# A change to a kernel

A Trainium2 kernel in raw Bass. Each change is traced through the code before it is run; then its result is given, and at the end why.

## The inputs

From the reference program:

~~~python
D_MODEL = 1024
BATCH = 1
SEQ = 256
DEPTH = 2
N_META = 16
LEAD = 128
PAD = LEAD - N_META
Q_BLOCK = 128
CHUNK = 64
EPS = 1e-6
NEG_INF = -1e30
MLA_HEADS = 8
MLA_Q_LORA = 256
MLA_KV_LORA = 128
MLA_NOPE = 64
MLA_ROPE = 32
MLA_V = 64
MLA_QK = MLA_NOPE + MLA_ROPE
MLA_VW = MLA_HEADS * MLA_V
ROPE_THETA = 10000.0
GLA_HEADS = 4
GLA_DK = 64
GLA_DV = 128
GLA_KW = GLA_HEADS * GLA_DK
GLA_VW = GLA_HEADS * GLA_DV
GLA_GATE_RANK = 16
GLA_GATE_NORM = 16.0
HGRN_HEADS = 4
HGRN_DK = 128
HGRN_DV = 128
HGRN_KW = HGRN_HEADS * HGRN_DK
HGRN_VW = HGRN_HEADS * HGRN_DV
N_BRANCH = 3
IN_SPLITS = (MLA_Q_LORA, MLA_KV_LORA, MLA_ROPE, GLA_KW, GLA_KW, GLA_VW, GLA_GATE_RANK, GLA_VW, HGRN_KW, HGRN_KW, HGRN_VW, HGRN_VW, N_BRANCH * D_MODEL)
IN_COLS = sum(IN_SPLITS)
D_FF = 2816
N_EXPERTS = 8
TOP_K = 2
D_EXPERT = 3584
MOE_BLOCK = 128
N_DENSE = (DEPTH + 1) // 2
N_MOE = DEPTH // 2
kernel_name = 'hybrid_mla_gla_hgrn2_moe_block'
~~~

The reference program's inputs, by name, type and shape:

~~~text
x: float32 [1, 256, 1024]
meta_tokens: float32 [16, 1024]
attn_norm: float32 [2, 1024]
w_in: float32 [2, 1024, 7088]
mla_cq_norm: float32 [2, 256]
w_mla_uq: float32 [2, 256, 768]
mla_ckv_norm: float32 [2, 128]
w_mla_ukv: float32 [2, 128, 1024]
mla_q_norm: float32 [2, 96]
mla_k_norm: float32 [2, 96]
w_gla_g2: float32 [2, 16, 256]
b_gla_g: float32 [2, 256]
gla_o_norm: float32 [2, 128]
hgrn_lower_bounds: float32 [2, 512]
hgrn_o_norm: float32 [2, 128]
w_mla_o: float32 [2, 512, 1024]
w_gla_o: float32 [2, 512, 1024]
w_hgrn_o: float32 [2, 512, 1024]
w_out: float32 [2, 1024, 1024]
ffn_norm: float32 [2, 1024]
w_ff_gate: float32 [1, 1024, 2816]
w_ff_up: float32 [1, 1024, 2816]
w_ff_down: float32 [1, 2816, 1024]
w_router: float32 [1, 1024, 8]
b_router: float32 [1, 8]
w_exp_gate: float32 [1, 8, 1024, 3584]
w_exp_up: float32 [1, 8, 1024, 3584]
w_exp_down: float32 [1, 8, 3584, 1024]
~~~

## The kernel

This version passes the check below. Parts that the changes do not touch are left out, as marked.

~~~python
from contextlib import ExitStack
import concourse.bass as bass
import numpy as np
from concourse import mybir
F32, F32R, I32 = mybir.dt.float32, mybir.dt.float32r, mybir.dt.int32
ALU = mybir.AluOpType
ACT = mybir.ActivationFunctionType
AX = mybir.AxisListType
P = 128
D = 1024
KD = D // P
META = 16
SEQ = 256
T = META + SEQ
DEPTH = 2
EPS = 1e-6
NEG = -1e30
GUARD = 40.0
HEADS, NOPE, ROPE, VDIM = 8, 64, 32, 64
QK = NOPE + ROPE
CH = 64
NCH = 5
LP = NCH * CH
OFF = CH - META
GLA_DK = 64
FF = 2816
NF = FF // P
NE = 8
DE = 3584
SWAP = np.roll(np.arange(ROPE), ROPE // 2)
COL = dict(dq=0, dkv=256, kr=384, gq=416, gk=672, gv=928, gd=1440, r=1456,
           hq=1968, hf=2480, hi=2992, hg=3504, gate=4016)
BLOCKS = ((0, META), (META, P), (META + P, P))
RAW, HI, LOOK, LOOK_LO = 6, 4, 3, 2
MRAW = 14
TWO = 2
SLOTS = MRAW // TWO
AHEAD = 2
ROWS = 32
N_T = 3
HALVES = (2, 3)
CAPS = tuple(ROWS * n for n in HALVES)
CAP = ROWS * N_T
PAIR_CAP = sum(CAPS)
FIRST_T = (0, HALVES[0])
TILES = sum(HALVES)
NQ = P // ROWS
MAX_PAIRS = 8
DQ = D // NQ
STRIPS = ((0, 1024), (1024, 1024), (2048, 1024), (3072, 512))
WIDE = STRIPS[:-1]
BOTH = 2
HALF_P = P // 2
N_DN = DE // P // 2
def expert_order():
    order, ends = [], []
    for s in range(len(WIDE)):
        for which in range(2):
            order += [(s, which, kt) for kt in range(0, KD, 2)]
            ends.append(len(order) - 1)
    order += [(len(WIDE), BOTH, kt) for kt in range(0, KD, 2)]
    ends += [len(order) - 1] * 2
    return order, ends[0::2], ends[1::2]
GATE_UP, GATE_END, UP_END = expert_order()
GU = len(GATE_UP)
ITEM = GU + N_DN
PAIR = 2 * ITEM
SCATTER_AT = 8
GATHER_AT = 12
TURNED_AT = 16
LOOP_SLOT = 16
MORE = (-1, 64, 128, 192, 1e9), (0, 64, 96, 160, 224)
FEW = (1, 1, 1, 1, 0), (1, -1, 1, 1, 1)
MANY = (0, 0, 0, 0, 0), (0, 1, 0, 0, 0)
STEPS = len(FEW[0])
def h_block(f):
    s = min(f // 8, len(WIDE))
    return s, f - 8 * s
def turned_at(s, t, j, tiles):
    return STRIPS[s][0] * tiles // NQ + (t * (4 if s == len(WIDE) else 8) + j) * ROWS
def hidden_row(b):
    s, j = h_block(b)
    if s < len(WIDE):
        q, f = divmod(np.arange(P), ROWS)
        return STRIPS[s][0] + DQ * q + ROWS * j + f
    back, p = divmod(np.arange(P), HALF_P)
    q, f = divmod(p, ROWS)
    return STRIPS[s][0] + DQ * q + P * (1 - back) + ROWS * j + f
PCOL = {}
def param_columns():
    at = 0
    for name, n in (("attn", 8), ("ffn", 8), ("cq", 2), ("ckv", 1), ("qn", 1), ("kn", 1), ("bg", 2),
                    ("glao", 1), ("hgrno", 1), ("lb", 4)):
        PCOL[name] = at
        at += n
    return at
NPAR = param_columns()
def chunk_cols(c):
    if c == 0:
        return slice(OFF, CH), slice(0, META)
    return slice(c * CH, (c + 1) * CH), slice(META + (c - 1) * CH, META + c * CH)
def live(layer, kind):
    return slice(META if layer == DEPTH - 1 and kind in ("gate", "r", "hg", "wo", "wout") else 0, T)
def asks(layer):
    return META if layer == DEPTH - 1 else 0
def layer_jobs(layer):
    def run(kind, *which):
        return [(kind, i) for i in which]
# ... lines 109 to 118 left out
def ff_jobs(layer):
    jobs = []
    for f in range(NF):
        jobs += [("fg", f), ("fu", f)]
    jobs += [("fd", 3 * m + j) for m in range(8) for j in range(3)]
    return [(layer, k, i) for k, i in jobs]
def tile_shape(kind, i):
    if kind == "wo":
        return 4, 256
    if kind == "fd":
        return min(8, NF - 8 * (i % 3)), P
    return KD, P
# ... lines 131 to 157 left out
def mla_steps(layer):
    out = [("ss", 0), ("vm", 0)]
    for h in range(0, HEADS, 2):
        for s in ("qk", "nrm", "sc", "rc", "pt"):
            out += [(s, h), (s, h + 1)]
        out += [("pv", h + 1)]
    return [(layer, s, i) for s, i in out + [("ot", t) for t in range(4)]]
def la_steps(layer, unit):
    if unit == 0:
        at = [("gz", 0, 3), ("scan", 0, 5), ("mul1", 0, 10), ("mul2", 0, 12), ("mul3", 0, 14)]
        vt = 20
    else:
        at = [("pre", 0, 5), ("scan", 0, 6), ("mul1", 0, 9), ("mul2", 0, 11), ("mul3", 0, 12)]
# ... lines 171 to 180 left out
LATE = dict(ss=(0, 1), vm=(1, 0), qk=(0, 1), nrm=(0, 1), sc=(2, 1), rc=(1, 0), pt=(1, 1), pv=(0, 1),
# ... lines 182 to 191 left out
        at = 2 * (g0 + kinds.index(("gd", 0))) + 2
# ... lines 193 to 202 left out
        for unit, first in enumerate((("gd", 0), ("f", 0), ("f", 2))):
# ... lines 204 to 210 left out
        for engine, late in zip(shares, (0, *LATE.get(s[1], (0, 0)))):
            shares[engine].setdefault(slot + late, []).append(s)
    return jobs, shares
def bass_hybrid_trunk(nc, A, out):
    jobs, shares = build_schedule()
    NG = len(jobs)
# ... lines 217 to 228 left out
    def J(layer, kind, i):
        return of_job[place[(layer, kind, i)]]
    def takes(part, s):
        return s[1] in part and (s[1] != "kt" or part is PE_PART or (part is ACT_PART) == (s[0] % 3 == 1))
    PE_PART = {"ss", "vm", "qk", "nrm", "sc", "pt", "pv", "gz", "vt", "kt", "ds", "a", "o", "n"}
    ACT_PART = {"ss", "vm", "qk", "nrm", "sc", "rc", "pt", "ot", "gz", "pre", "scan", "mul1", "mul2", "vt", "kt",
                "o"}
    DVE_PART = {"ss", "qk", "ks", "nrm", "sc", "rc", "pt", "pv", "ot", "gz", "scan", "mul1", "mul2", "mul3", "kt",
# ... lines 237 to 239 left out
    MLA_NAMES = {"ss", "vm", "qk", "ks", "nrm", "sc", "rc", "pt", "pv", "ot"}
    for e, (engine, have) in enumerate(zip(shares, (PE_PART, ACT_PART, DVE_PART))):
# ... lines 242 to 246 left out
    def N(where, name, i, engine):
        return number[(where, name, i)][("pe", "act", "dve").index(engine)]
    ORDER = {1: 0, 2: 1, 0: 2}
    def mixed_by(layer, b, m):
        return 16 * layer + 8 * (ORDER[b] - 1) + m + 1
    def heads_of(unit):
        return 4 if unit % 3 == 0 else 2
    with ExitStack() as ctx:
        def sb(name, shape, dt=F32, c=ctx):
            return c.enter_context(nc.sbuf_tensor(name, shape, dt))
        def sem(name):
            return ctx.enter_context(nc.semaphore(name))
        bank = [ctx.enter_context(nc.psum_tensor(f"bank{i}", [P, 512], F32)) for i in range(8)]
# ... lines 260 to 262 left out
        C = sb("C", [P, A["consts"].shape[1]])
# ... lines 264 to 270 left out
        def gate_of(b, m):
            return (O[:, m // 4, m % 4, :], mixed[:, m, :], gt[:, m, :])[b]
        cc = {}
        at = 0
# ... lines 275 to 285 left out
        UH = sb("UH", [P, KD, T], F32R, mix)
        UL = sb("UL", [P, KD, T], F32R, mix)
        ez = sb("ez", [P, 2, T], c=mix)
        tok = ExitStack()
        OH = sb("OH", [P, 4, T], F32R, tok)
        OL = sb("OL", [P, 4, T], F32R, tok)
        Q, K, G, B, X, QE, KE = (sb(n, [P, 2, LP], c=tok) for n in ("Q", "K", "G", "B", "X", "QE", "KE"))
# ... lines 293 to 295 left out
        VT = sb("VT", [P, 4, T], c=tok)
        V = sb("V", [P, 2, 512], c=tok)
        V0 = sb("V0", [P, 512], c=tok)
        KLT = sb("KLT", [P, 4, 256], c=tok)
        S = sb("S", [P, 4, 4, P], c=tok)
        AT = sb("AT", [P, 2, 3 * P], c=tok)
        AT_RT = sb("AT_RT", [P, 2, T], c=tok)
        turn = AT_RT[CH:P]
        ob = sb("ob", [P, 2, 384], c=tok)
        rl = sb("rl", [P, 2, 8], c=tok)
        O = sb("O", [P, 2, 4, T], c=tok)
# ... lines 307 to 323 left out
        OT = sb("OT", [P, 4, T], c=tok)
        tok.close()
        dense = ExitStack()
        HH = sb("HH", [P, NF, T], F32R, dense)
        HL = sb("HL", [P, NF, T], F32R, dense)
        XH = sb("XH", [P, KD, T], F32R, dense)
        XL = sb("XL", [P, KD, T], F32R, dense)
        dense.close()
        mix.close()
        turned_hs = sb("turned_hs", [P, DE * CAP // P])
        xt = sb("xt", [P, TILES, KD, ROWS])
        utok = sb("utok", [P, 2, D])
        acc = sb("acc", [P, 2, D])
        sg = sb("sg", [P, N_T * DQ])
        hs = sb("hs", [P, N_T * DQ])
        ysb = sb("ysb", [P, TILES, DQ])
        turned_w = sb("turned_w", [P, TILES, SEQ])
# ... lines 341 to 358 left out
        MC = sb("MC", [P, A["moe_consts"].shape[1]])
        mc = {}
        at = 0
# ... lines 362 to 365 left out
        slot_rows = nc.dram_tensor("slot_rows", (P, 8), F32, kind="Internal").ap()
# ... lines 367 to 390 left out
        u_whole, u_hi, u_split = sem("u_whole"), sem("u_hi"), sem("u_split")
        utok_made, acc_loaded = sem("utok_made"), sem("acc_loaded")
        logits_ready, router_diff, router_exp = sem("logits_ready"), sem("router_diff"), sem("router_exp")
        chosen, ranked, items_ready = sem("chosen"), sem("ranked"), sem("items_ready")
        count_ready, ranks_read = sem("count_ready"), sem("ranks_read")
        w_made, slots_made, slots_stored, slots_landed = (
            sem("w_made"), sem("slots_made"), sem("slots_stored"), sem("slots_landed"))
        sel_made, sel_moved, sel_begun = sem("sel_made"), sem("sel_moved"), sem("sel_begun")
        turned_w_made, row_moved, both_made = sem("turned_w_made"), sem("row_moved"), sem("both_made")
        scattered, added, last_scattered, last_added = (
            sem("scattered"), sem("added"), sem("last_scattered"), sem("last_added"))
        x_gathered, x_front, x_back = sem("x_gathered"), sem("x_front"), sem("x_back")
        chunk_done, sg_made, h_made, h_turned = sem("chunk_done"), sem("sg_made"), sem("h_made"), sem("h_turned")
        y_made = sem("y_made")
        out_stored = sem("out_stored")
        class Steps:
            def __init__(self, eng, s):
                self.eng, self.s, self.n = eng, s, 0
            def __call__(self, ins):
                ins.then_inc(self.s, 1)
                self.n += 1
            def wait(self):
                self.eng.wait_ge(self.s, self.n)
        def drained(eng, o):
            eng.wait_ge(bank_free[o % 2], o // 2 + 1)
        def tile_source(layer, kind, i):
            r, c = tile_shape(kind, i)
            return A["w_dense"][place[(layer, kind, i)], :, 0:r * c].rearrange("p (r c) -> p r c", r=r), (r, c)
        def expert_chunk(e, k):
            return A["w_exp"][bass.ds(e, 1), k // TWO, :, :].rearrange("o p c -> (o p) c")
# ... lines 421 to 432 left out
        def squares_of_act(phase, m):
            return KD * phase - KD // 2 + m + 1 if phase else m // 2 + 1
# ... lines 435 to 440 left out
        def _(sp):
            def load_chunk(e, k):
                slot = k // TWO % SLOTS
                sp.dma_start(chunk[slot][:], expert_chunk(e, k)).then_inc(mlanded[slot], 16)
            def first_chunks(g):
                last_wo = J(DEPTH - 1, "wo", 3)
                if g == NG - AHEAD - 1:
                    sp.wait_ge(stream_done, last_wo["part"] + last_wo["parts"])
                    sp.wait_ge(mix_done, 16 * DEPTH)
                    sp.dma_start(MC[:], A["moe_consts"]).then_inc(moe_const, 16)
                if NG - AHEAD - 1 <= g < NG - 1:
                    load_chunk(0, TWO * (g - (NG - AHEAD - 1)))
            for n in range(KD // 2):
                sp.dma_start(hT[:, 2 * n:2 * n + 2, :], A["tokens"][:, 2 * n:2 * n + 2, :]).then_inc(x_landed[n], 16)
            sp.dma_start(par[:], A["params"]).then_inc(par_landed, 16)
            for g, (layer, kind, i) in enumerate(jobs):
                if g == 2:
                    sp.dma_start(C[:, 2 * P:], A["consts"][:, 2 * P:]).then_inc(const_landed, 16)
                if layer == DEPTH - 1 and kind == "r" and i == 0:
                    sp.dma_start(wr[:], A["w_router"][0].rearrange("(k p) e -> p k e", p=P)).then_inc(router_landed, 16)
                    sp.dma_start(brb[:], A["b_router"][0:1, :].broadcast_to([P, NE])).then_inc(router_landed, 16)
                if kind == "gk" and i == 0:
                    if layer:
                        drained(sp, J(layer, "dq", 0)["out"] - 1)
                        drained(sp, J(layer, "dq", 0)["out"] - 2)
                    sp.dma_start(wuq[:], A["w_uq"][layer]).then_inc(small_landed, 16)
                    sp.dma_start(wukv[:], A["w_ukv"][layer]).then_inc(small_landed, 16)
                    sp.dma_start(wg2[:], A["w_gla_g2"][layer]).then_inc(small_landed, 16)
                if g >= RAW:
                    sp.wait_ge(stream_done, of_job[g - RAW]["part"] + of_job[g - RAW]["parts"])
                src, (r, c) = tile_source(layer, kind, i)
                sp.dma_start(raw[g % RAW][:, 0:r * c].rearrange("p (r c) -> p r c", r=r), src).then_inc(landed[g % RAW], 16)
                first_chunks(g)
            for k in range(TWO * AHEAD, MRAW, TWO):
                load_chunk(0, k)
            for k in range(MRAW, ITEM, TWO):
                sp.wait_ge(chunk_done, k - MRAW + TWO)
                load_chunk(0, k)
            sp.wait_ge(items_ready, 1)
            sp.wait_ge(count_ready, 2)
            n_before = sp.value_load(nit_i[0:1, 1:2], min_val=0, max_val=MAX_PAIRS - 1)
            with nc.Fori(0, n_before, engines=bass.OrderedEngineSet([sp.engine]), hint_back_edge=True) as i:
                e = sp.value_load(it_i[0:1, bass.ds(i * 2 + 1, 1)], min_val=0, max_val=NE - 1)
                for k in range(0, ITEM, TWO):
                    sp.wait_ge(chunk_done, i * PAIR + (ITEM + k - MRAW + TWO))
                    load_chunk(e, k)
                e = sp.value_load(it_i[0:1, bass.ds(i * 2 + 2, 1)], min_val=0, max_val=NE - 1)
                for k in range(0, ITEM, TWO):
                    sp.wait_ge(chunk_done, i * PAIR + (PAIR + k - MRAW + TWO))
                    load_chunk(e, k)
            e = sp.value_load(it_i[0:1, bass.ds(n_before * 2 + 1, 1)], min_val=0, max_val=NE - 1)
            for k in range(0, ITEM, TWO):
                sp.wait_ge(chunk_done, n_before * PAIR + (ITEM + k - MRAW + TWO))
                load_chunk(e, k)
            for b in range(2):
                sp.wait_ge(last_added, b + 1)
                sp.dma_start(out[0, b * P:(b + 1) * P, :], acc[:, b, :]).then_inc(out_stored, 16)
            sp.wait_ge(out_stored, 32)
        @block.gpsimd
        def _(pool):
            for g, (layer, kind, i) in enumerate(jobs):
                if g in squares_at and squares_at[g][1]:
                    phase, m = squares_at[g]
                    pool.wait_ge(norm_sq, squares_of_act(phase, m))
                    if m > 1:
                        pool.wait_ge(sq_added, (KD - 2) * (phase - 1) + m - 1)
                    pool.tensor_tensor(gt[:, 0, :], gt[:, 0, :], gt[:, m, :], ALU.add).then_inc(sq_added, 1)
                if kind == "wo" and ORDER[i // 4] == 1:
                    for half in range(2):
                        b, m = i // 4, 2 * (i % 4) + half
                        o = J(layer, kind, i)["out"] + half
                        drained(pool, o)
                        drained(pool, J(layer, "wo", 4 + i % 4)["out"] + half)
                        c = live(layer, kind)
                        pool.tensor_tensor(mixed[:, m, c], mixed[:, m, c], gate_of(b, m)[:, c], ALU.add).then_inc(mix_done, 1)
            pool.wait_ge(norm_r, len(norm_before) + 2)
            pool.memset(ysb[:], 0.0).then_inc(y_made, 1)
            pool.memset(turned_w[:], 0.0).then_inc(turned_w_made, 1)
            pool.wait_ge(slots_made, 1)
            pool.wait_ge(w_made, 1)
            pool.dma_start(slot_rows, slot_w[:].rearrange("p w n b -> p (w n b)")).then_inc(slots_stored, 16)
            pool.wait_ge(slots_stored, 16)
            pool.dma_start(token_slots[:].rearrange("p q w n b -> p (q w n b)"),
                           slot_rows.rearrange("(o q) c -> o (q c)", o=1).broadcast_to([P, 8 * P])
                           ).then_inc(slots_landed, 16)
        @block.scalar
        def _(act):
            st = Steps(act, act_step)
            A_ = nc.scalar.activation
            def split_hi(g):
                layer, kind, i = jobs[g]
                n = tile_source(layer, kind, i)[1]
                n = n[0] * n[1]
                act.wait_ge(landed[g % RAW], 16 * (g // RAW + 1))
                if g >= HI:
                    act.wait_ge(stream_done, of_job[g - HI]["part"] + of_job[g - HI]["parts"])
                A_(hi[g % HI][:, 0:n], raw[g % RAW][:, 0:n], ACT.Copy).then_inc(hi_made, 1)
            def square(phase, m):
                if phase == 0:
                    act.wait_ge(x_landed[m // 2], 16)
                else:
                    drained(act, norm_after[phase] + m)
                A_(gt[:, m, :], hT[:, m, :], ACT.Square).then_inc(norm_sq, 1)
            def raw_hi(m):
                drained(act, norm_after[1] + m)
                A_(XH[:, m, :], hT[:, m, :], ACT.Copy,
                   scale=par[:, 0, PCOL["ffn"] + m:PCOL["ffn"] + m + 1]).then_inc(x_hi, 1)
            def root(phase):
                act.wait_ge(norm_sum, phase + 1)
                st(A_(rr[:], bank[2][:, 0:T], ACT.Ln, bias=eps[:, 0:1], scale=1.0 / D))
                st.wait()
                A_(rr[:], rr[:], ACT.Exp, scale=-0.5).then_inc(norm_r, 1)
            def norm(phase):
                if phase:
                    square(phase, KD - 1)
                root(phase)
                for k in range(KD):
                    act.wait_ge(u_whole, KD * whole_before[phase] + k + 1)
                    A_(UH[:, k, :], mixed[:, k, :], ACT.Copy).then_inc(u_hi, 1)
            def sigmoid(x, ps, made, read):
                A_(x, ps, ACT.Relu, bias=guard[:, 0:1]).then_inc(read[0], 1)
                act.wait_ge(*read)
                st(A_(x, x, ACT.Exp, bias=guard[:, 0:1], scale=-1.0))
                st.wait()
                st(A_(x, x, ACT.Ln, bias=1.0))
                st.wait()
                A_(x, x, ACT.Exp, scale=-1.0).then_inc(made, 1)
            def evacuate(g):
# ... lines 569 to 581 left out
                elif kind == "gq":
                    A_(Q[:, i, OFF:LP], ps, ACT.Copy, scale=GLA_DK ** -0.5).then_inc(free, 1)
                elif kind == "gd":
                    st(A_(gdT[:], ps[0:16], ACT.Copy))
                    A_(kr_sq, ps[NOPE:QK], ACT.Square).then_inc(kr_read, 1)
                elif kind == "v":
                    A_(VT[:, i if i < 4 else (i - 4) % 2, :], ps, ACT.Copy).then_inc(free, 1)
                elif kind == "f":
                    sigmoid(X[:, i % 2, OFF:LP], ps, f_sig, (free, o // 2 + 1))
# ... lines 591 to 605 left out
            def mixture_hi(g):
                layer, kind, i = jobs[g]
                if kind == "wo" and ORDER[i // 4] == 2:
                    for m in (2 * i, 2 * i + 1):
                        act.wait_ge(mix_done, mixed_by(layer, 0, m))
                        c = live(layer, kind)
                        A_(UH[:, m, c], mixed[:, m, c], ACT.Copy).then_inc(mixed_hi, 1)
            def mla(layer, name, i):
                p = i % 2
# ... lines 615 to 622 left out
                elif name == "vm":
                    st(A_(vtok[:, 0, :], bank[4][:], ACT.Copy))
                    st(A_(vtok[:, 1, :], bank[5][:], ACT.Copy))
                    st(A_(rope_sum[:, 0:T], bank[3][:, 0:T], ACT.Copy))
                    A_(vtok[:, 2, :], bank[2][:], ACT.Copy).then_inc(mla_act, 1)
                elif name == "qk":
                    if i >= 2:
# ... lines 630 to 664 left out
                elif name == "pt":
                    A_(ptf[:, p, :], Mb[:, 0:384], ACT.Copy).then_inc(mla_act, 1)
                elif name == "ot":
                    act.wait_ge(mla_dve, N(layer, "pv", 2 * i + 1, "dve"))
                    act.wait_ge(stream_done, J(layer, "wo", 11)["part"] + 2)
                    A_(OH[:, i, asks(layer):], OT[:, i, asks(layer):], ACT.Copy).then_inc(mla_act, 1)
            def la(unit, name, i):
                scale = 1.0 / 16 if unit % 3 == 0 else 1.0
                layer = unit // 3
                L = bank[6 + i % 2]
# ... lines 675 to 697 left out
                elif name == "vt":
                    act.wait_ge(la_psum, N(unit, name, i, "pe"))
                    w = heads_of(unit) * P
                    if i == 0:
                        A_(V0[:, 0:w], L[:, 0:w], ACT.Copy).then_inc(la_act, 1)
                    else:
                        A_(V[:, i - 1, 0:w], L[:, 0:w], ACT.Copy).then_inc(la_act, 1)
                elif name == "kt":
                    act.wait_ge(la_psum, N(unit, name, i, "pe"))
                    if i == 0:
                        st(A_(KLT[0:META, 0, :], L[0:META, 0:256], ACT.Copy))
                        st(A_(KLT[0:CH, 1, :], L[0:CH, 256:512], ACT.Copy))
                        A_(KLT[CH:P, 2, :], L[CH:P, 256:512], ACT.Copy).then_inc(la_act, 1)
                    else:
                        A_(KLT[0:CH, 3, :], L[0:CH, 0:256], ACT.Copy).then_inc(la_act, 1)
                elif name == "o":
                    act.wait_ge(la_psum, N(unit, name, i, "pe"))
# ... lines 715 to 770 left out
            for half in range(2):
                act.wait_ge(turned_h, half + 1)
                A_(acc[:, 0, half * 512:(half + 1) * 512], bank[2 + half][:], ACT.Copy).then_inc(acc_loaded, 1)
            act.sem_inc(sg_made, 1)
            act.wait_ge(x_gathered, 1)
            A_(xt[:, 0:HALVES[0], 0:4, :], bank[4][:, 0:4 * CAPS[0]].rearrange("p (k t r) -> p t k r", k=4, r=ROWS),
               ACT.Copy).then_inc(x_front, 1)
            for half in range(2):
                act.wait_ge(turned_h, half + 3)
                A_(acc[:, 1, half * 512:(half + 1) * 512], bank[6 + half][:], ACT.Copy).then_inc(acc_loaded, 1)
            act.wait_ge(count_ready, 2)
            n_pairs = act.value_load(nit_i[0:1, 0:1], min_val=1, max_val=MAX_PAIRS)
            act.preload_act_table_set("silu_and_others")
            with nc.Fori(0, n_pairs, engines=bass.OrderedEngineSet([act.engine]), hint_back_edge=True) as i:
                for h, tiles in enumerate(HALVES):
                    t0 = FIRST_T[h]
                    for k in range(ITEM):
                        if h == 0 and k in (GATHER_AT, GU):
# ... lines 789 to 791 left out
                            A_(xt[:, a:b, 0:4, :], bank[6][:, 0:4 * ROWS * (b - a)].rearrange(
                                "p (k t r) -> p t k r", k=4, r=ROWS), ACT.Copy).then_inc(x_front, 1)
                        if k in GATE_END:
                            s_ = GATE_END.index(k)
                            n, p0 = (HALF_P, HALF_P) if s_ == len(WIDE) else (P, 0)
                            act.wait_ge(chunk_done, i * PAIR + (h * ITEM + k + 1))
                            act.wait_ge(h_made, i * (2 * len(STRIPS)) + (h * len(STRIPS) + s_ + 1))
                            ins = A_(sg[p0:P, 0:2 * DQ], bank[0][0:n, 0:2 * DQ], ACT.Silu)
                            if tiles == 3:
                                ins = A_(sg[p0:P, 2 * DQ:3 * DQ], bank[1][0:n, 0:DQ], ACT.Silu)
                            ins.then_inc(sg_made, 1)
                        if k == ITEM - 1:
                            act.wait_ge(chunk_done, i * PAIR + (h * ITEM + ITEM))
                            act.wait_ge(scattered, i + 1)
                            for t in range(tiles):
                                ins = A_(ysb[:, t0 + t, :], bank[4 + t // 2][:, t % 2 * DQ:(t % 2 + 1) * DQ], ACT.Copy)
                            ins.then_inc(y_made, 1)
        @block.vector
        def _(dve):
            st = Steps(dve, dve_step)
            E = nc.vector
            TT, TS, STT, CP = E.tensor_tensor, E.tensor_scalar, E.scalar_tensor_tensor, E.tensor_copy
            def split_lo(g):
                layer, kind, i = jobs[g]
                n = tile_source(layer, kind, i)[1]
                n = n[0] * n[1]
                dve.wait_ge(hi_made, g + 1)
                TT(lo[g % RAW][:, 0:n], raw[g % RAW][:, 0:n], hi[g % HI][:, 0:n].bitcast(F32),
                   ALU.subtract).then_inc(lo_made, 1)
            def norm(phase, gain):
                dve.wait_ge(norm_r, phase + 1)
                for k in range(KD + 2):
                    if k < KD:
                        STT(mixed[:, k, :], hT[:, k, :], gain[:, k:k + 1], rr[:], ALU.mult, ALU.mult).then_inc(u_whole, 1)
                    if k >= 2:
                        m = k - 2
                        dve.wait_ge(u_hi, KD * whole_before[phase] + m + 1)
                        TT(UL[:, m, :], mixed[:, m, :], UH[:, m, :].bitcast(F32), ALU.subtract).then_inc(u_ready, 1)
            def polish(roots):
                for r, a, x, n in roots:
                    st(STT(a, r, -0.5 / n, r, ALU.mult, ALU.mult))
                st.wait()
                for r, a, x, n in roots:
                    st(STT(a, x, EPS * n, a, ALU.add, ALU.mult))
                st.wait()
                for r, a, x, n in roots:
                    st(STT(r, a, 1.5, r, ALU.add, ALU.mult))
                st.wait()
            def zero_pads():
                for t in (Q, K, G):
                    st(E.memset(t[:, :, 0:OFF], 0.0))
                st(E.memset(AT[:], 0.0))
                st(E.memset(KLT[:], 0.0))
                st(E.memset(ptm[:], 0.0))
                st(E.memset(rl[:], 0.0))
                st(E.memset(ob[:, :, 256:384], 0.0))
                st(E.memset(pr[:, :, 416:416 + P], 0.0))
# ... lines 849 to 926 left out
            def raw_lo(m):
                dve.wait_ge(x_hi, m + 1)
                STT(XL[:, m, :], hT[:, m, :], par[:, 0, PCOL["ffn"] + m:PCOL["ffn"] + m + 1],
                    XH[:, m, :].bitcast(F32), ALU.mult, ALU.subtract).then_inc(x_ready, 1)
# ... lines 931 to 1045 left out
            def la(unit, name, i):
                layer, u = divmod(unit, 3)
                L = bank[6 + i % 2]
# ... lines 1049 to 1195 left out
            R = lambda n: rt[:, n, :, :]
# ... lines 1197 to 1200 left out
            def pick_first(which, values, eq, sel):
                st(E.tensor_reduce(top[:, :, which:which + 1], values, AX.X, ALU.max))
                st.wait()
                st(TT(eq, values, top[:, :, which:which + 1].broadcast_to([P, 2, NE]), ALU.is_equal))
                st.wait()
                for b in range(2):
                    st(E.tensor_tensor_scan(tmp[:, b, :], eq[:, b, :], eq[:, b, :], 0.0, ALU.add, ALU.bypass))
                st.wait()
                st(STT(sel, tmp, 1.0, eq, ALU.is_equal, ALU.mult))
                st.wait()
# ... lines 1211 to 1278 left out
            st.wait()
            TS(it_i[:], first, float(NE - 1), None, ALU.min).then_inc(items_ready, 1)
            st(TT(start, end, nb, ALU.subtract))
            st(TS(moved, surplus, float(PAIR_CAP), float(-CAPS[0]), ALU.mult, ALU.add))
# ... lines 1283 to 1327 left out
            with nc.Fori(0, n_pairs, engines=bass.OrderedEngineSet([dve.engine]), hint_back_edge=True) as i:
                for h, tiles in enumerate(HALVES):
                    for k in range(ITEM):
                        if h == 0 and k == SCATTER_AT:
                            dve.wait_ge(x_gathered, i * 4 + 2)
                            for n in range(2):
# ... lines 1334 to 1338 left out
                                ins.then_inc(sel_begun, 1)
                                dve.wait_ge(sel_begun, i * 2 + (n + 1))
                                for b in range(2):
                                    ins = STT(sel[1 - n][:, b, :], iota[:, 0:w], slot[:, 1, b:b + 1], sel_one[:, b, 0:w],
                                              ALU.is_equal, ALU.add)
                                ins.then_inc(sel_made, 1)
                                dve.wait_ge(sel_made, i * 2 + (n + 2))
                            dve.wait_ge(added, i + 1)
                            dve.wait_ge(scattered, i + 1)
                            for q in range(NQ):
                                a = acc[:, :, q * DQ:(q + 1) * DQ]
                                ins = TT(a, a, bank[4 + q][:].rearrange("p (b c) -> p b c", b=2), ALU.add)
                            ins.then_inc(added, 1)
                        if h == 0 and k in (GATHER_AT, GU):
                            n = int(k == GU)
                            dve.wait_ge(x_gathered, i * 4 + (2 * n + 4))
                            a, b = (FIRST_T[1], TILES) if n == 0 else (0, FIRST_T[1])
                            CP(xt[:, a:b, 4:8, :], bank[7][:, 0:4 * ROWS * (b - a)].rearrange(
                                "p (k t r) -> p t k r", k=4, r=ROWS)).then_inc(x_back, 1)
                        if h == 1 and k == 2:
                            dve.wait_ge(slots_landed, 16)
                            dve.wait_ge(scattered, i + 1)
                            TS(row_of[:, 0:TILES], row_of[:, 0:TILES], float(PAIR_CAP), None, ALU.add).then_inc(row_moved, 1)
                            dve.wait_ge(row_moved, i + 1)
                            for t in range(TILES):
# ... lines 1364 to 1368 left out
                            dve.wait_ge(both_made, i + 1)
                            TT(turned_w[:], both_w[:, :, 0, :], both_w[:, :, 1, :], ALU.add).then_inc(turned_w_made, 1)
                        if k in UP_END:
                            s_ = UP_END.index(k)
                            w = tiles * STRIPS[s_][1] // NQ
                            done = 2 * len(STRIPS)
                            dve.wait_ge(sg_made, i * done + (h * len(STRIPS) + s_ + 2))
                            dve.wait_ge(chunk_done, i * PAIR + (h * ITEM + k + 1))
                            dve.wait_ge(h_turned, i * done + (h * len(STRIPS) + s_ + 1))
                            if s_ < len(WIDE):
                                ins = TT(hs[:, 0:2 * DQ], sg[:, 0:2 * DQ], bank[2][:, 0:2 * DQ], ALU.mult)
                                if tiles == 3:
                                    ins = TT(hs[:, 2 * DQ:3 * DQ], sg[:, 2 * DQ:3 * DQ], bank[3][:, 0:DQ], ALU.mult)
                            else:
                                for n in range(2):
                                    to = hs[HALF_P * (1 - n):HALF_P * (2 - n), 0:w].rearrange("p (t c) -> p t c", t=tiles)
                                    g_ = sg[HALF_P:P, 0:tiles * DQ].rearrange("p (t n c) -> p t n c", t=tiles, n=2)[:, :, n, :]
                                    for t0, t1, b_ in ((0, 2, 0), (2, 3, 1))[:tiles - 1]:
                                        up = bank[b_][HALF_P:P, 0:(t1 - t0) * DQ].rearrange("p (t n c) -> p t n c",
                                                                                            t=t1 - t0, n=2)[:, :, n, :]
                                        ins = TT(to[:, t0:t1, :], g_[:, t0:t1, :], up, ALU.mult)
                            ins.then_inc(h_made, 1)
                            dve.wait_ge(h_made, i * done + (h * len(STRIPS) + s_ + 2))
                            at = turned_at(s_, 0, 0, tiles)
                            E.transpose(turned_hs[:, at:at + w], hs[:, 0:w]).then_inc(h_turned, 1)
            dve.wait_ge(added, n_pairs + 1)
            for b in range(2):
                dve.wait_ge(last_scattered, b + 1)
                for q in range(NQ):
                    a = acc[:, b, q * DQ:(q + 1) * DQ]
                    ins = TT(a, a, bank[4 * b + q][:, b * DQ:(b + 1) * DQ], ALU.add)
                ins.then_inc(last_added, 1)
        @block.tensor
        def _(pe):
            MM, TR = pe.matmul, pe.transpose
            def norm(phase):
                for k in range(1, KD, 2) if phase == 0 else (KD - 2, KD - 1):
                    ins = sum_squares(phase, k)
                ins.then_inc(norm_sum, 1)
            def sum_squares(phase, m):
                if phase and m < KD - 1:
                    pe.wait_ge(sq_added, (KD - 2) * phase)
                    return MM(bank[2][:, 0:T], ones, gt[:, 0, :], start=True, stop=False)
                if phase == 0:
                    pe.wait_ge(pair_added, m // 2 + 1)
                else:
                    pe.wait_ge(norm_sq, squares_of_act(phase, m))
                return MM(bank[2][:, 0:T], ones, gt[:, m, :], start=phase == 0 and m == 1, stop=m == KD - 1)
            def product(ps, g, k, row, xh_, xl_, first, last, c0=0):
                h, l = hi[g % HI][:, c0:c0 + P], lo[g % RAW][:, c0:c0 + P]
                MM(ps, h, xh_, start=first, stop=False)
                MM(ps, h, xl_, start=False, stop=False)
                return MM(ps, l, xh_, start=False, stop=last)
# ... lines 1422 to 1465 left out
            def mla(layer, name, i):
# ... lines 1467 to 1493 left out
                elif name == "nrm":
# ... lines 1495 to 1497 left out
                    M = Ma if p else Mb
# ... lines 1499 to 1532 left out
            def la(unit, name, i):
                layer, u = divmod(unit, 3)
                L = bank[6 + i % 2]
# ... lines 1536 to 1615 left out
            def keep_busy(n):
                for _ in range(n):
                    MM(bank[3][:, 0:T], ez[:, 0, 0:P], ez[:, 0, :], start=True, stop=True)
# ... lines 1619 to 1624 left out
            def logits(k):
                pe.wait_ge(u_whole, KD * whole_before[len(norm_before) + 1] + k + 1)
                for b in range(2):
                    ins = MM(bank[4 + b][:, 0:NE], mixed[:, k, META + b * P:META + (b + 1) * P], wr[:, k, :],
                             start=k == 0, stop=k == KD - 1)
                return ins
# ... lines 1631 to 1658 left out
            logits(7).then_inc(logits_ready, 1)
            def turn_tokens(src, first, b, done):
                for half in range(2):
                    for k in range(4):
                        ins = TR(bank[first + half][:, k * P:(k + 1) * P],
                                 src[:, 4 * half + k, META + b * P:META + (b + 1) * P], ident)
                    ins.then_inc(done, 1)
# ... lines 1666 to 1674 left out
            for c0, last_w in ((8, tri), (16, ones)):
                MM(bank[5][:, c0:c0 + 8], ones, cs[:, 0, :], start=True, stop=False)
                ins = MM(bank[5][:, c0:c0 + 8], last_w, cs[:, 1, :], start=False, stop=True)
            ins.then_inc(ranked, 1)
            def gather(bank0, h):
                cap = CAPS[h]
                for half in range(2):
                    for k in range(4):
                        for b in range(2):
                            c0 = (4 * half + k) * P
                            ins = MM(bank[bank0 + half][:, k * cap:(k + 1) * cap], utok[:, b, c0:c0 + P],
                                     sel[h][:, b, :], start=b == 0, stop=b == 1)
                    ins.then_inc(x_gathered, 1)
            def scatter(bank0, b, tiles):
                for t in tiles:
                    for q in range(NQ):
                        rows = slice(q * ROWS, (q + 1) * ROWS)
                        ins = MM(bank[bank0 + q][:, b * DQ:(b + 1) * DQ], turned_w[rows, t, b * P:(b + 1) * P],
                                 ysb[rows, t, :], start=t == 0, stop=t == TILES - 1)
                return ins
            pe.wait_ge(utok_made, 4)
            for _ in range(3):
                MM(bank[0][:, 0:T], ident, C[:, 0:T], start=True, stop=True)
            pe.wait_ge(sel_made, 1)
            pe.wait_ge(ranks_read, 1)
            gather(4, 0)
            pe.wait_ge(count_ready, 2)
            n_pairs = pe.value_load(nit_i[0:1, 0:1], min_val=1, max_val=MAX_PAIRS)
            turn_tokens(hT, 6, 1, turned_h)
            with nc.Fori(0, n_pairs, engines=bass.OrderedEngineSet([pe.engine]), hint_back_edge=True,
                         head_slot={pe.engine: LOOP_SLOT}) as i:
                for h, tiles in enumerate(HALVES):
                    done = 2 * len(STRIPS)
                    for k in range(ITEM):
                        kk = h * ITEM + k
                        if h == 0 and k == SCATTER_AT:
                            pe.wait_ge(acc_loaded, 4)
                            pe.wait_ge(turned_w_made, i + 1)
                            pe.wait_ge(y_made, i * 2 + 1)
                            pe.wait_ge(x_back, i * 2 + 1)
                            for b in range(2):
                                ins = scatter(4, b, range(TILES))
                            ins.then_inc(scattered, 1)
                        if h == 0 and k in (GATHER_AT, GU):
                            n = int(k == GU)
                            pe.wait_ge(sel_made, i * 2 + (n + 2))
                            if n == 0:
                                pe.wait_ge(added, i + 2)
                            else:
                                pe.wait_ge(x_front, i * 2 + 2)
                                pe.wait_ge(x_back, i * 2 + 2)
                            gather(6, 1 - n)
# ... lines 1727 to 1731 left out
                        if k < GU:
# ... lines 1733 to 1739 left out
                            if kt0 == 0:
                                pe.wait_ge(h_made if which == 1 else sg_made, i * done + (h * len(STRIPS) + s_ + 1))
                            for r in range(2):
                                for t in range(tiles):
                                    for q in range(NQ):
                                        ins = MM(bank[b_ + t // 2][q * ROWS:(q + 1) * ROWS, t % 2 * DQ:(t % 2 + 1) * DQ],
                                                 xt[:, FIRST_T[h] + t, kt0 + r, :],
                                                 w_[:, (r * NQ + q) * DQ:(r * NQ + q + 1) * DQ],
                                                 start=kt0 + r == 0 and t % 2 == 0, stop=kt0 + r == KD - 1,
                                                 skip_group_check=t < 2)
                        else:
                            d = k - GU
                            for r in range(2):
                                f = 2 * d + r
                                s_, j = h_block(f)
                                if j == 0:
                                    pe.wait_ge(h_turned, i * done + (h * len(STRIPS) + s_ + 2))
                                for t in range(tiles):
                                    at = turned_at(s_, t, j, tiles)
                                    for q in range(NQ):
                                        ins = MM(bank[4 + t // 2][q * ROWS:(q + 1) * ROWS, t % 2 * DQ:(t % 2 + 1) * DQ],
                                                 turned_hs[:, at:at + ROWS],
                                                 w_[:, (r * NQ + q) * DQ:(r * NQ + q + 1) * DQ],
                                                 start=f == 0 and t % 2 == 0, stop=f == DE // P - 1,
                                                 skip_group_check=t < 2)
                        ins.then_inc(chunk_done, 1)
            pe.wait_ge(turned_w_made, n_pairs + 1)
            pe.wait_ge(x_front, n_pairs * 2 + 1)
            pe.wait_ge(x_back, n_pairs * 2 + 1)
            scatter(0, 0, range(HALVES[0]))
            pe.wait_ge(y_made, n_pairs * 2 + 1)
            scatter(0, 0, range(HALVES[0], TILES)).then_inc(last_scattered, 1)
            scatter(4, 1, range(TILES)).then_inc(last_scattered, 1)
CONSTS = [("ident", P), ("ones", P), ("cos", T), ("smask", 432), ("cmask", P),
          ("reset", LP), ("pair", P)]
MOE_CONSTS = [("iota", P), ("tri", P), ("more", STEPS * NE), ("sizes", 2 * STEPS * NE), ("twice", NE),
              ("items", NE), ("rows", 8)]
def constants():
    c = {n: np.zeros((P, w), np.float32) for n, w in CONSTS}
    p = np.arange(P)
    c["ident"][p, p] = 1
    c["ones"][:] = 1
# ... lines 1782 to 1794 left out
    first = np.arange(NE) > 0
    table = lambda rows: np.tile(np.stack([np.asarray(r, np.float32)[first.astype(int)] for r in zip(*rows)]).reshape(1, -1),
                                 (P, 1))
    m = dict(iota=np.tile(p[None, :], (P, 1)), tri=p[:, None] < p[None, :], more=table(MORE),
             sizes=np.concatenate([table(FEW), table(MANY)], 1), twice=np.tile(2 * np.arange(NE)[None, :], (P, 1)),
             items=np.tile(np.arange(NE)[None, :], (P, 1)), rows=np.zeros((P, 8)))
# ... lines 1801 to 1803 left out
WEIGHTS = ["w_gla_g2", "w_router", "b_router"]
# ... lines 1805 to 1818 left out
    ins = {n: np.ascontiguousarray(a[n]) for n in WEIGHTS + []}
# ... lines 1820 to 1846 left out
def kernel(**inputs):
    import concourse.bacc as _bacc
    from concourse.bass_utils import run_bass_kernel_spmd as _run
    nc = _bacc.Bacc("TRN2", target_bir_lowering=False, num_devices=1)
    arrays = {f"in_{n}": a for n, a in lay_out(inputs).items()}
    A = {n[3:]: nc.dram_tensor(n, a.shape, mybir.dt.from_np(a.dtype), kind="ExternalInput").ap()
         for n, a in arrays.items()}
    out = nc.dram_tensor("out", (1, SEQ, D), F32, kind="ExternalOutput").ap()
    bass_hybrid_trunk(nc, A, out)
    return _run(nc, [arrays], core_ids=[0]).results[0]["out"]
~~~

## The check

Each version is built for the chip and then run in the instruction-level simulator with its race detector on. The run must end, and the outputs must be finite and agree with the reference within bounds. A version can fail by a data race, a semaphore race, a deadlock, NaN or inf, wrong values, a read of memory that it has not written, or a refusal by the build. The simulator fills memory that was never written with NaN and refuses most reads of bytes that still belong to an earlier tile.

## Change 1, to the kernel above

~~~diff
--- before.py
+++ after.py
@@ -803,8 +803,9 @@
                         if k == ITEM - 1:
                             act.wait_ge(chunk_done, i * PAIR + (h * ITEM + ITEM))
                             act.wait_ge(scattered, i + 1)
-                            for t in range(tiles):
-                                ins = A_(ysb[:, t0 + t, :], bank[4 + t // 2][:, t % 2 * DQ:(t % 2 + 1) * DQ], ACT.Copy)
+                            ins = A_(ysb[:, t0:t0 + 2, :].rearrange("p t c -> p (t c)"), bank[4][:], ACT.Copy)
+                            if tiles == 3:
+                                ins = A_(ysb[:, t0 + 2, :], bank[5][:, 0:DQ], ACT.Copy)
                             ins.then_inc(y_made, 1)
         @block.vector
         def _(dve):
@@ -1345,9 +1346,10 @@
                                 dve.wait_ge(sel_made, i * 2 + (n + 2))
                             dve.wait_ge(added, i + 1)
                             dve.wait_ge(scattered, i + 1)
-                            for q in range(NQ):
-                                a = acc[:, :, q * DQ:(q + 1) * DQ]
-                                ins = TT(a, a, bank[4 + q][:].rearrange("p (b c) -> p b c", b=2), ALU.add)
+                            for b in range(2):
+                                for d in range(2):
+                                    a = acc[:, b, d * 512:(d + 1) * 512]
+                                    ins = TT(a, a, bank[4 + 2 * b + d][:], ALU.add)
                             ins.then_inc(added, 1)
                         if h == 0 and k in (GATHER_AT, GU):
                             n = int(k == GU)
@@ -1394,9 +1396,9 @@
             dve.wait_ge(added, n_pairs + 1)
             for b in range(2):
                 dve.wait_ge(last_scattered, b + 1)
-                for q in range(NQ):
-                    a = acc[:, b, q * DQ:(q + 1) * DQ]
-                    ins = TT(a, a, bank[4 * b + q][:, b * DQ:(b + 1) * DQ], ALU.add)
+                for d in range(2):
+                    a = acc[:, b, d * 512:(d + 1) * 512]
+                    ins = TT(a, a, bank[2 * b + d][:], ALU.add)
                 ins.then_inc(last_added, 1)
         @block.tensor
         def _(pe):
@@ -1685,12 +1687,25 @@
                             ins = MM(bank[bank0 + half][:, k * cap:(k + 1) * cap], utok[:, b, c0:c0 + P],
                                      sel[h][:, b, :], start=b == 0, stop=b == 1)
                     ins.then_inc(x_gathered, 1)
-            def scatter(bank0, b, tiles):
-                for t in tiles:
+            def scatter_two(bank0, t0):
+                first = t0 == 0
+                for turn in range(2):
+                    for g in range(NQ):
+                        t, d = divmod(g, 2)
+                        b = t if turn == 0 else 1 - t
+                        rows = slice(g * ROWS, (g + 1) * ROWS)
+                        ins = MM(bank[bank0 + 2 * b + d][:], turned_w[rows, t0 + t, b * P:(b + 1) * P],
+                                 ysb[rows, t0:t0 + 2, :].rearrange("p t c -> p (t c)"),
+                                 start=first and turn == 0, stop=False, skip_group_check=True)
+                return ins
+            def scatter_third(bank0):
+                for turn in range(2):
                     for q in range(NQ):
+                        d, b = q // 2, (q + turn) % 2
                         rows = slice(q * ROWS, (q + 1) * ROWS)
-                        ins = MM(bank[bank0 + q][:, b * DQ:(b + 1) * DQ], turned_w[rows, t, b * P:(b + 1) * P],
-                                 ysb[rows, t, :], start=t == 0, stop=t == TILES - 1)
+                        ins = MM(bank[bank0 + 2 * b + d][:, q % 2 * DQ:(q % 2 + 1) * DQ],
+                                 turned_w[rows, TILES - 1, b * P:(b + 1) * P], ysb[rows, TILES - 1, :],
+                                 start=False, stop=turn == 1, skip_group_check=True)
                 return ins
             pe.wait_ge(utok_made, 4)
             for _ in range(3):
@@ -1712,9 +1727,9 @@
                             pe.wait_ge(turned_w_made, i + 1)
                             pe.wait_ge(y_made, i * 2 + 1)
                             pe.wait_ge(x_back, i * 2 + 1)
-                            for b in range(2):
-                                ins = scatter(4, b, range(TILES))
-                            ins.then_inc(scattered, 1)
+                            for t in FIRST_T:
+                                scatter_two(4, t)
+                            scatter_third(4).then_inc(scattered, 1)
                         if h == 0 and k in (GATHER_AT, GU):
                             n = int(k == GU)
                             pe.wait_ge(sel_made, i * 2 + (n + 2))
@@ -1754,22 +1769,26 @@
                                 s_, j = h_block(f)
                                 if j == 0:
                                     pe.wait_ge(h_turned, i * done + (h * len(STRIPS) + s_ + 2))
-                                for t in range(tiles):
+                                for g in range(NQ):
+                                    t, c = divmod(g, 2)
                                     at = turned_at(s_, t, j, tiles)
+                                    ins = MM(bank[4][g * ROWS:(g + 1) * ROWS, :], turned_hs[:, at:at + ROWS],
+                                             w_[:, (2 * r + c) * 512:(2 * r + c + 1) * 512],
+                                             start=f == 0, stop=f == DE // P - 1)
+                                if tiles == 3:
+                                    at = turned_at(s_, 2, j, tiles)
                                     for q in range(NQ):
-                                        ins = MM(bank[4 + t // 2][q * ROWS:(q + 1) * ROWS, t % 2 * DQ:(t % 2 + 1) * DQ],
-                                                 turned_hs[:, at:at + ROWS],
+                                        ins = MM(bank[5][q * ROWS:(q + 1) * ROWS, 0:DQ], turned_hs[:, at:at + ROWS],
                                                  w_[:, (r * NQ + q) * DQ:(r * NQ + q + 1) * DQ],
-                                                 start=f == 0 and t % 2 == 0, stop=f == DE // P - 1,
-                                                 skip_group_check=t < 2)
+                                                 start=f == 0, stop=f == DE // P - 1)
                         ins.then_inc(chunk_done, 1)
             pe.wait_ge(turned_w_made, n_pairs + 1)
             pe.wait_ge(x_front, n_pairs * 2 + 1)
             pe.wait_ge(x_back, n_pairs * 2 + 1)
-            scatter(0, 0, range(HALVES[0]))
+            scatter_two(0, 0)
             pe.wait_ge(y_made, n_pairs * 2 + 1)
-            scatter(0, 0, range(HALVES[0], TILES)).then_inc(last_scattered, 1)
-            scatter(4, 1, range(TILES)).then_inc(last_scattered, 1)
+            scatter_two(0, FIRST_T[1])
+            scatter_third(0).then_inc(last_scattered, 2)
 CONSTS = [("ident", P), ("ones", P), ("cos", T), ("smask", 432), ("cmask", P),
           ("reset", LP), ("pair", P)]
 MOE_CONSTS = [("iota", P), ("tri", P), ("more", STEPS * NE), ("sizes", 2 * STEPS * NE), ("twice", NE),
~~~

### Trace

1. The hunks, in order.
- H1 (ACT, `k == ITEM - 1`): one copy of all `bank[4]` into `ysb[:, t0:t0 + 2, :]`, plus `bank[5][:, 0:DQ]` into `ysb[:, t0 + 2, :]` for three tiles; `y_made` as before.
- H2 (DVE loop): adds `bank[4 + 2b + d]` whole into `acc[:, b, d*512:(d+1)*512]`; `added`.
- H3 (DVE tail): the same from `bank[2b + d]`, banks 0..3; `last_scattered`, `last_added`.
- H4 (PE): `scatter` becomes `scatter_two` and `scatter_third`; banks `bank0..bank0+3`, `turned_w`, `ysb`, new start/stop flags.
- H5 (PE loop): calls them with `bank0 = 4`; `scattered`.
- H6 (PE down projection): tiles 0 and 1 go to `bank[4]` quadrants with 512 columns; tile 2 to `bank[5]`. The tail scatter uses banks 0..3 and `then_inc(last_scattered, 2)`.

2. Constants: ROWS = 32, NQ = 4, DQ = 256, HALVES = (2, 3), FIRST_T = (0, 2), TILES = 5, DE // P = 28.

3. Layout of `ysb`. Before: `ysb[q*32 + r, t, c]` held tile t, slot row r, output column q*256 + c. After H6, with `t, c = divmod(g, 2)`, quadrant g of `bank[4]` holds tile g // 2, slot row r, output columns (g % 2)*512 onward. The weight slice `(2r + c)*512` equals `r*1024 + c*512`, which covers old quarters 2c and 2c+1 of the same row block r. H1 copies those 512 columns into `ysb[:, t0:t0+2, :]`, contiguous since `ysb` is [P, 5, 256]. So partition g*32 + r of that pair now holds tile t0 + g // 2. Tile 4 keeps the old layout.

4. Does the scatter read it consistently? `scatter_two` takes `ysb[rows g, t0:t0+2]` (tile t0 + t, column half d) and `turned_w[rows g, t0 + t, b*P:(b+1)*P]`, writing `bank0 + 2b + d`. The old `scatter` used `turned_w[rows q, t, b*P:...]` for every q against quarter q of the same 32 slots, so each quadrant of `turned_w` must hold the same weights for tile t. The lines that build `both_w` (1364 to 1368) are left out; the old use with all four quadrants is what shows the replication. Over turns 0 and 1, each g meets b = t and b = 1 − t, so each (tile, d, b) appears once: 2 × 2 × 2 = 8 matmuls. `scatter_third`: quadrant q holds columns q*256, sent to bank `2b + q // 2`, columns `q % 2 * DQ`, both b over two turns. That is column half d = q // 2, offset (q % 2)*256, matching H2's `acc[:, b, d*512:...]`. The arithmetic agrees.

5. Start flags in the scatter. `scatter_two(4, 0)`, turn 0: g0 → b0,d0 → bank 4; g1 → bank 5; g2 → b1,d0 → bank 6; g3 → bank 7. Each has `start=True` and writes 128 partitions × 512 columns. The Trainium skill, page "PSUM — Partial Sum Buffer", states that a first matmul clears the written-bits of its bank and quadrants and later ones add where bits are set. Every bank is opened once and filled whole, so turn 1, `scatter_two(4, 2)` (`first` false) and `scatter_third` all accumulate. In the tail, banks 0..3 are opened the same way by `scatter_two(0, 0)`.

6. Start flags in the down projection. At f = 0 four starts hit four different quadrants of `bank[4]`, then four of `bank[5]`; each quadrant has one group only. Output width is 512 fp32, one bank. `skip_group_check` is dropped, and no two groups share a bank × quadrant any longer.

7. Row tiles sharing a bank. The same page warns that two TensorE writes from different row tiles of one tiling mode into one bank × quadrant raise a collision, and software must keep them apart. K is 32 here, so g is the row tile. Old order: bank `bank0 + q` was written only by row tile q, always. New order of (row tile → bank) in the loop:
- `scatter_two`, turn 0: 0→4, 1→5, 2→6, 3→7.
- turn 1: g0 has b = 1 → bank 6; g1 → 7; g2 has b = 0 → 4; g3 → 5.
- next `scatter_two`, turn 0: 0→4 again, two instructions after 2→4.
- `scatter_third`, turn 0: q0 → 4, q1 → b1,d0 → 6, q2 → b0,d1 → 5, q3 → 7; turn 1: q0 → 6, q1 → 4, q2 → 7, q3 → 5.

Every output spans all 128 partitions. Bank 4 is written by row tile 0 at instruction 1 and row tile 2 at instruction 7. Bank 6 is written by row tile 2 at instruction 3 and row tile 0 at instruction 5.

8. Does anything separate them? No `wait_ge` and no `then_inc` lies between the twenty-four matmuls; only the last carries `scattered`. The Trainium skill, page "TensorE: Matmul & The Clock Gate", states that matmuls start and end in program order but those on different row groups run concurrently. Test bank 6: instruction 5 (row 0) queues behind instruction 1 (row 0) on the same rows, but instruction 3 (row 2) ends after instruction 1, so 5 may begin while 3 still writes bank 6. The gap is at best a matter of timing; no semaphore or drain orders the pair. This is a PSUM bank conflict between row tiles, first met at i = 0, `k == SCATTER_AT`, where `ysb` and `turned_w` are the zeros from the GpSimd memsets.

9. Semaphores in the loop. `scattered` still rises by 1 a trip; DVE waits `scattered >= i + 1` and ACT the same before overwriting `ysb`. H1's last copy carries `y_made` in both halves (the `bank[4]` copy at tiles = 2, the `bank[5]` copy at tiles = 3). The waits guarding banks 4..7 before the scatter (`acc_loaded`, `x_back`, `y_made >= 2i + 1`) are unchanged, and the banks are the same set. `bank[5]` is untouched by the half with two tiles, as before.

10. The tail. `scatter_two(0, 0)` reads `ysb` tiles 0..1 before the `y_made` wait, as `scatter(0, 0, range(2))` did, and it now writes banks 1..3 whole rather than half. The old code wrote the same four banks at that point, so readers of banks 0..3 were already finished through `h_turned` and `chunk_done` order. `last_scattered` jumps 0 → 2 on one instruction; both DVE waits (≥ 1, ≥ 2) are met by that single increment, which follows every matmul. A compute increment of 2 has no use in the printed passing code; the builder's treatment is not printed. H3 reads banks 0,1 for b = 0 and 2,3 for b = 1, matching `2b + d`. The row-tile pattern of step 7 repeats on banks 0..3.

11. Weighing. Data layout, start flags, semaphore counts and first writes all close. The open fault is steps 7 and 8: different row tiles write one bank with no ordering between them, met on the first trip of the loop. The alternating turns keep each group of four on distinct banks, so a detector that models only such groups would let it pass. The increment by 2 is a smaller, later risk. The forecast is a data race in the form of a PSUM bank conflict.

Verdict before the run: it fails with a data race (chance of passing: 42 in 100).

### Result

The version failed with a data race.

~~~text
PsumBankConflict: PSUM bank conflict (core 0): PE WRITE(bank6) and the earlier PE WRITE(bank6) both use PSUM bank 6, partitions 0-31, and nothing orders them: the earlier instruction is PE instruction #6067 and engine PE is only synchronized with PE instructions through #5936. PSUM collision: two Tensor Engine matmuls from different row tiles (stationary operands at SBUF partitions 64 and 0, tiling mode 32x128) write the same PSUM bank quadrant (partitions 0-127 and 0-127) without ordering. The PE array runs different row tiles of one tiling mode concurrently; on trn2 this is NRT error 1004 (PSUM_COLLISION) at 4 or more fp32 columns per matmul and silently wrong sums at 1-2 columns.
Prior Instruction I-13221 :  PE Matmult out=[dt.float32@bank6_set:[[512, 128], [1, 512]]] in=[dt.float32@ysb_set+81920:[[1280, 32], [1, 512]], dt.float32@turned_w_set+82304:[[1280, 32], [1, 128]]] start_tensor_calc=True stop_tensor_calc=False tile_size=(32, 128) tile_position=(64, 0) 
Current Instruction I-13223 :  PE Matmult out=[dt.float32@bank6_set:[[512, 128], [1, 512]]] in=[dt.float32@ysb_set:[[1280, 32], [1, 512]], dt.float32@turned_w_set+128:[[1280, 32], [1, 128]]] start_tensor_calc=False stop_tensor_calc=False tile_size=(32, 128) tile_position=(0, 0) 
~~~

## Trying a fix

Steps 7 and 8 found it: PE I-13221 is g = 2, turn 0 (partition 64), and I-13223 is g = 0, turn 1 (partition 0), both on bank 6. Each later group of four needs a semaphore wait, in `scatter_two`, `scatter_third` and the tail.

~~~diff
--- before.py
+++ after.py
@@ -403,4 +403,5 @@
         chunk_done, sg_made, h_made, h_turned = sem("chunk_done"), sem("sg_made"), sem("h_made"), sem("h_turned")
         y_made = sem("y_made")
+        row_turn = sem("row_turn")
         out_stored = sem("out_stored")
         class Steps:
@@ -1688,7 +1689,9 @@
                                      sel[h][:, b, :], start=b == 0, stop=b == 1)
                     ins.then_inc(x_gathered, 1)
-            def scatter_two(bank0, t0):
+            def scatter_two(bank0, t0, n):
                 first = t0 == 0
                 for turn in range(2):
+                    if t0 + turn:
+                        pe.wait_ge(row_turn, n + (t0 + turn))
                     for g in range(NQ):
                         t, d = divmod(g, 2)
@@ -1698,7 +1701,9 @@
                                  ysb[rows, t0:t0 + 2, :].rearrange("p t c -> p (t c)"),
                                  start=first and turn == 0, stop=False, skip_group_check=True)
+                    ins.then_inc(row_turn, 1)
                 return ins
-            def scatter_third(bank0):
+            def scatter_third(bank0, n):
                 for turn in range(2):
+                    pe.wait_ge(row_turn, n + (4 + turn))
                     for q in range(NQ):
                         d, b = q // 2, (q + turn) % 2
@@ -1707,4 +1712,6 @@
                                  turned_w[rows, TILES - 1, b * P:(b + 1) * P], ysb[rows, TILES - 1, :],
                                  start=False, stop=turn == 1, skip_group_check=True)
+                    if turn == 0:
+                        ins.then_inc(row_turn, 1)
                 return ins
             pe.wait_ge(utok_made, 4)
@@ -1729,6 +1736,6 @@
                             pe.wait_ge(x_back, i * 2 + 1)
                             for t in FIRST_T:
-                                scatter_two(4, t)
-                            scatter_third(4).then_inc(scattered, 1)
+                                scatter_two(4, t, i * 5)
+                            scatter_third(4, i * 5).then_inc(scattered, 1)
                         if h == 0 and k in (GATHER_AT, GU):
                             n = int(k == GU)
@@ -1786,8 +1793,8 @@
             pe.wait_ge(x_front, n_pairs * 2 + 1)
             pe.wait_ge(x_back, n_pairs * 2 + 1)
-            scatter_two(0, 0)
+            scatter_two(0, 0, n_pairs * 5)
             pe.wait_ge(y_made, n_pairs * 2 + 1)
-            scatter_two(0, FIRST_T[1])
-            scatter_third(0).then_inc(last_scattered, 2)
+            scatter_two(0, FIRST_T[1], n_pairs * 5)
+            scatter_third(0, n_pairs * 5).then_inc(last_scattered, 2)
 CONSTS = [("ident", P), ("ones", P), ("cos", T), ("smask", 432), ("cmask", P),
           ("reset", LP), ("pair", P)]
~~~

Within a group of four, every row tile has its own bank; between groups PE now waits for the previous group's last matmul. Each scatter adds five increments, so the bases `i * 5` and `n_pairs * 5` match, and no wait precedes its increment. Risks left are one more semaphore, the increment of `last_scattered` by 2, and columns whose last matmul in `scatter_third` has `stop=False`. None looks likely to fail. Chance of passing: 82 in 100.

The patched version passed the check.

The run confirms that a wait before each later group of four clears the fault in the loop and the tail; the patched version was not run on a chip. The patch cures it: all five boundaries change the row tile of each bank, so no wait is spare as the groups are ordered. Given up is the overlap of neighbouring groups. The three listed risks, the added semaphore, `stop=False` and the increment by 2, passed the check.

## Why change 1 failed

The rule is the one that step 7 takes from the skill page on PSUM, and the message agrees: matmuls from different row tiles of one tiling mode must not write one bank × quadrant unordered. The old `scatter` was safe because `bank0 + q` stayed with row tile q.

One increment on a group's last matmul covers all four, since matmuls end in program order.

A chip is at risk too: at 512 columns, if the two writes overlap, error 1004 is raised (no chip was run).

The trace in hindsight. Steps 7 and 8 decided it.

Step 9, "`bank[5]` is untouched by the half with two tiles": the scatter at `h == 0` writes it; what holds is that that half's down projection leaves it alone. Step 10, "banks 1..3 whole rather than half": banks 0..3, all four.

Step 11's doubt is settled: the detector compares across turns. `then_inc(last_scattered, 2)` stays in the patched version, so build and simulator accept it; the Trainium skill, page "Trainium Kernel Development and Optimization", gives compute increments as 1. Step 4 inferred the replication of `turned_w` from the old `scatter`, since the lines that build `both_w` are left out; the patched version pairs slices of `turned_w` with columns of other quarters and passes, which bears the inference out.

To carry over. When a change remaps row-tiled matmuls to PSUM banks, list the row tile and bank of each matmul in issue order. Wherever a bank × quadrant passes from one row tile to another of the same tiling mode, check that the later write is ordered after the earlier matmul's completion, for example by a wait on that matmul or on one issued after it.
